# A change to a kernel

A Trainium2 kernel in Tile. Each change is traced through the code before it is run; then its result is given, and at the end why.

## The inputs

From the reference program:

~~~python
D_MODEL = 1024
BATCH = 1
SEQ = 256
DEPTH = 4
N_MIXERS = 3
PLE_DIM = 256
D_FF = 4 * D_MODEL
EPS = 1e-6
NEG_INF = -1e30
S5_GROUP = 16
S5_GROUPS = D_MODEL // S5_GROUP
S5_STATE = 64
S5_CHUNK = 128
FOX_HEADS = 16
FOX_HEAD_DIM = D_MODEL // FOX_HEADS
FOX_IN = 3 * D_MODEL + FOX_HEADS
Q_BLOCK = 128
GLA_HEADS = 4
GLA_KD = D_MODEL // 2
GLA_VD = D_MODEL
GLA_DK = GLA_KD // GLA_HEADS
GLA_DV = GLA_VD // GLA_HEADS
GLA_RANK = 16
GLA_GATE_NORM = 16.0
GLA_CHUNK = 64
GLA_IN = 2 * GLA_KD + 2 * GLA_VD + GLA_RANK
N_A = (DEPTH + 2) // 3
N_B = (DEPTH + 1) // 3
N_C = DEPTH // 3
kernel_name = "hybrid_s5_fox_gla_trunk"
_drawn_inputs = setup_inputs
def setup_inputs(seed: int = 0) -> dict:
    key = jax.random.key(seed)
    ks = iter(jax.random.split(key, 40))
    f32 = jnp.float32
    def nrm(shape, scale):
        return jax.random.normal(next(ks), shape, f32) * scale
    def gain(shape):
        return 1.0 + nrm(shape, 0.02)
    D = D_MODEL
    inputs = {}
    inputs['x'] = nrm((BATCH, SEQ, D), 1.0)
    inputs['p'] = nrm((DEPTH, BATCH, SEQ, PLE_DIM), 1.0)
    inputs['norm_mix'] = gain((DEPTH, D))
    inputs['norm_mlp'] = gain((DEPTH, D))
    inputs['norm_ple'] = gain((DEPTH, D))
    inputs['s5_w_in'] = nrm((N_A, D, D), D ** -0.5)
    inputs['s5_lam_re'] = -0.5 + nrm((N_A, S5_GROUPS, S5_STATE), 0.01)
    inputs['s5_lam_im'] = (math.pi * jnp.arange(S5_STATE, dtype=f32))[None, None, :] + nrm((N_A, S5_GROUPS, S5_STATE), 0.01)
    inputs['s5_log_dt'] = jax.random.uniform(next(ks), (N_A, S5_GROUPS), f32, minval=math.log(1e-3), maxval=math.log(1e-1))
    inputs['s5_b_re'] = nrm((N_A, S5_GROUPS, S5_STATE, S5_GROUP), (2 * S5_GROUP) ** -0.5)
    inputs['s5_b_im'] = nrm((N_A, S5_GROUPS, S5_STATE, S5_GROUP), (2 * S5_GROUP) ** -0.5)
    inputs['s5_c_re'] = nrm((N_A, S5_GROUPS, S5_GROUP, S5_STATE), (S5_STATE) ** -0.5)
    inputs['s5_c_im'] = nrm((N_A, S5_GROUPS, S5_GROUP, S5_STATE), (S5_STATE) ** -0.5)
    inputs['s5_d'] = nrm((N_A, D), 1.0)
    inputs['s5_w_glu'] = nrm((N_A, D, 2 * D), D ** -0.5)
    inputs['s5_w_out'] = nrm((N_A, D, D), D ** -0.5)
    inputs['fox_w_in'] = nrm((N_B, D, FOX_IN), D ** -0.5)
    inputs['fox_b_f'] = jax.random.uniform(next(ks), (N_B, FOX_HEADS), f32, minval=1.0, maxval=5.0)
    inputs['fox_w_out'] = nrm((N_B, D, D), D ** -0.5)
    inputs['gla_w_in'] = nrm((N_C, D, GLA_IN), D ** -0.5)
    inputs['gla_w_g2'] = nrm((N_C, GLA_RANK, GLA_KD), GLA_RANK ** -0.5)
    inputs['gla_b_g'] = nrm((N_C, GLA_KD), 0.1)
    inputs['gla_norm'] = gain((N_C, GLA_VD))
    inputs['gla_w_out'] = nrm((N_C, GLA_VD, D), GLA_VD ** -0.5)
    inputs['mlp_w1'] = nrm((DEPTH, D, D_FF), D ** -0.5)
    inputs['mlp_w2'] = nrm((DEPTH, D_FF, D), D_FF ** -0.5)
    inputs['ple_proj'] = nrm((DEPTH, PLE_DIM, D), PLE_DIM ** -0.5)
    inputs['ple_gate'] = nrm((DEPTH, D, D), D ** -0.5)
    inputs['final_norm'] = gain((D,))
    return inputs
def setup_inputs(seed=0):
    import zlib
    import numpy as np
    out = dict(_drawn_inputs(seed))
    spreads = {}
    factors = {'norm_mix': 3.358,
     'norm_ple': 8.0,
     's5_lam_re': 8.0,
     'gla_b_g': 4.121,
     'gla_norm': 8.0,
     'final_norm': 2.745}
    for name, (base, spread) in spreads.items():
        noise = np.random.default_rng([zlib.crc32(name.encode()), seed]).standard_normal(out[name].shape)
        drawn = base * np.exp(spread * noise) if base else spread * noise
        out[name] = __import__('jax').numpy.asarray(drawn.astype(out[name].dtype))
    for name, factor in factors.items():
        out[name] = (out[name] * factor).astype(out[name].dtype)
    return out
~~~

## The kernel

This version passes the check below. Parts that the changes do not touch are left out, as marked.

~~~python
import math
from contextlib import contextmanager, nullcontext
import concourse.bass as bass
import concourse.tile as tile
from concourse import mybir
from concourse.masks import make_identity
from concourse._compat import with_exitstack
F32 = mybir.dt.float32
F32R = mybir.dt.float32r
BF16 = mybir.dt.bfloat16
AF = mybir.ActivationFunctionType
ALU = mybir.AluOpType
AX = mybir.AxisListType
PSUM = bass.MemoryType.PSUM
T, D, FF, DEPTH = 256, 1024, 4096, 4
EPS = 1e-6
UK = 2
BUFS = {"raw": 3, "wh": 4, "wl": 4, "x4": 4, "m4": 6, "win": 1, "c4": 6, "qo": 2, "tm": 3, "s2": 10, "a2": 4, "wt": 4, "g2": 2, "bx": 1,
        "v1": 2, "acc": 3, "wk": 3, "po": 1, "mk": 1}
FIRST = """f0 C0 o0 C3 r0 z1 u0 r1 k0 i0 D6 r3 j2 w2 w3 R0 f1 C2 m0 C1 D7 x0 R1 D4 f3 P0 w6 d1 w4 K0 D5 o1 u1 k1 s0 r2 i1 e0 d0 w5 i3 R2 p0 y0 R3 f2 m1 p1 x1 t0 K1 o2
s1 u2 j3 d4 w7 u3 k2 e1 a0 i2 K2 l4 b0 m2 y1 d2 m3 o3 d5 t1 d3 x2 s2 e2 a1 P1 x3 l5 k3 b1 s3 e3 d7 y2 p2 t2 g2 K3 p3 l7 d6 y3 l6 a2 t3 g0 g3 b2 a3 b3 g1"""
PLAIN = "d0 d1 d2 d3".split()
LATER = """D0 D1 D2 c0 w0 C1 w1 u0 d0 F0 f0 n0 z0 q0 W2 m0 D3 C0 x0 D5 q1 F1 d1 w3 u1 D4 C2 s0 D7 e0 l1 f1 w4 m1 l0 D6 w5 u2 y0 x1 d2 F2 w6 s1 f2 v7 m2 g0 x2 q2 u3 P0
e1 p0 f3 d3 F3 a0 s2 y1 C3 p1 t1 m3 x3 e2 g1 b0 l3 d4 l2 y2 b1 s3 t2 l4 g2 a1 e3 P1 d6 p2 p3 d5 l6 l5 a2 q3 y3 t3 g3 d7 l7 b2 a3 b3"""
MLP = "f0 f1 f2 s00 f3 s10 s20 s30 s01 s11 f4 s21 f5 s31 f6 s40 f7 s50 s60 s70 s41 s51 s61 s71"
def _turn():
    import numpy as np
    left, parts = 2.0 * math.pi, []
    for bits in (12, 12, 24):
        m, e = math.frexp(left)
        c = math.ldexp(round(m * 2 ** bits), e - bits)
        parts.append(float(np.float32(c)))
        left -= parts[-1]
    return parts
TURN = _turn()
def drain(steps):
    while True:
        try:
            next(steps)
        except StopIteration as e:
            return e.value
class Trunk:
    def __init__(self, ctx, tc, A):
        self.tc, self.nc, self.A = tc, tc.nc, A
# ... lines 45 to 47 left out
        self.wp = pool("wp", bufs=4)
        self.sc = pool("sc", bufs=2)
        self.dram = pool("dram", bufs=1, space=bass.MemoryType.DRAM)
        self.sm = pool("sm", bufs=4)
        self.pp = pool("pp", bufs=4, space=PSUM)
# ... lines 53 to 55 left out
        P = 128
# ... lines 57 to 71 left out
        nc.gpsimd.memset(self.mean, 1.0 / D)
# ... lines 73 to 80 left out
        eyes = self.t2("eyes", (P, 64))
# ... lines 82 to 98 left out
    def in_order(self, *engines):
        traced = self.nc.cur_bb.bb.instructions
        before = traced[-1]
        yield
        start = next(k for k in reversed(range(len(traced))) if traced[k] is before) + 1
        for e in engines:
            last = None
            for i in [i for i in traced[start:] if i.engine == e]:
                if last is not None:
                    self.tc.add_manual_dep(i, last.name, mybir.DependencyInfo(mybir.DependencyClass.NoSync, mybir.DependencyReason.DATA), reason="in_order")
                last = i
    @contextmanager
    def held(self, until):
        traced = self.nc.cur_bb.bb.instructions
        before = traced[-1]
        yield
        start = next(k for k in reversed(range(len(traced))) if traced[k] is before) + 1
# ... lines 116 to 128 left out
    def t2(self, name, shape=(128, 512), dt=F32, tag="s2"):
        return self.sc.tile(list(shape), dt, name=name, tag=tag, bufs=BUFS[tag])
    def a2(self, name, shape=(128, 512), dt=F32):
        return self.t2(name, shape, dt, "a2")
    def g2(self, name, shape=(128, 512), dt=F32):
        return self.t2(name, shape, dt, "g2")
    def f2(self, name, shape=(128, 2, T), dt=F32):
        return self.t2(name, shape, dt, "s2")
    def t4(self, name, shape=(128, 1024), dt=F32, tag="m4"):
        return self.sc.tile(list(shape), dt, name=name, tag=tag, bufs=BUFS[tag])
    def small(self, name, shape, dt=F32, bufs=2):
        return self.sm.tile(list(shape), dt, name=name, bufs=bufs)
    def psum(self, shape=(128, 512), tag="wk"):
        return self.pp.tile(list(shape), F32, name=tag, tag=tag, bufs=BUFS[tag])
    def ktiles(self, name, n=8, tag="x4"):
        return [self.t4(name, (128, 2, 2, T), F32R, tag) for _ in range(n // 2)]
    def raw(self, src, nk, nc_):
        raw = self.wp.tile([128, nk, nc_], F32, name="raw", tag="raw", bufs=BUFS["raw"])
# ... lines 147 to 149 left out
    def parts(self, raw, scale=None):
        nc = self.nc
        hi, lo = (self.wp.tile(list(raw.shape), F32R, name=n, tag=t, bufs=BUFS[t]) for n, t in (("whi", "wh"), ("wlo", "wl")))
        if scale is None:
            nc.scalar.copy(hi, raw)
            with self.tc.issue_after(self.lo_after[0].ins) if self.lo_after else nullcontext():
                self.last_lo = nc.vector.tensor_tensor(lo, raw, hi.bitcast(F32), ALU.subtract)
        else:
            nc.scalar.mul(hi, raw, scale)
            nc.vector.scalar_tensor_tensor(lo, raw, scale, hi.bitcast(F32), ALU.mult, ALU.subtract)
        return hi, lo
    def unit(self, src, nk, nc_, scale=None):
        return self.parts(self.raw(src, nk, nc_), scale)
    def units(self, w, nk, cb, scale=None):
        for k in range(0, nk, UK):
            yield k, self.unit(w[k * 128:(k + UK) * 128, cb * 512:(cb + 1) * 512], UK, 512, scale)
    def col(self, ps, x, hi, lo, first, last):
        mm = self.nc.tensor.matmul
        mm(ps, hi, x[:, 0], start=first, stop=False, skip_group_check=True)
        mm(ps, hi, x[:, 1], start=False, stop=False, skip_group_check=True)
        self.last_mm = mm(ps, lo, x[:, 0], start=False, stop=last, skip_group_check=True)
    def dense(self, x, w, evac, cbs=(0, 1), scale=None, mid=None, tags=("acc", "acc")):
        nk = 2 * len(x)
        i = 0
        for cb in cbs:
            ps = [self.psum((128, 2, T), tags[cb % 2]) for _ in range(2)]
            for k0, (hi, lo) in self.units(w, nk, cb, scale):
                self.pairs(ps, x, hi, lo, k0, k0 == 0, k0 + UK == nk)
                if mid and i in mid:
                    mid[i]()
                i += 1
            for n in range(2):
                evac(cb * 2 + n, ps[n])
    def pairs(self, ps, x, hi, lo, k, first, last):
        for n in range(4):
            s = slice(n * 128, (n + 1) * 128)
            for i in range(UK):
                self.col(ps[n // 2][:, n % 2], x[(k + i) // 2][:, (k + i) % 2], hi[:, i, s], lo[:, i, s], first and i == n % 2 == 0,
                         last and i == UK - 1)
    def plain(self, ps, x, raw, first, last):
        for n in range(4):
            for i in range(UK):
                self.last_mm = self.nc.tensor.matmul(ps[n // 2][:, n % 2], raw[:, i, n * 128:(n + 1) * 128], x[:, i], start=first and i == n % 2 == 0,
                                                     stop=last and i == UK - 1, skip_group_check=True)
    def wide(self, ps, x, hi, lo, k, first, last):
        mm = self.nc.tensor.matmul
        for n in range(4):
            s = slice(n * 128, (n + 1) * 128)
            v = [x[(k + i) // 2][:, (k + i) % 2] for i in range(UK)]
            for i in range(UK):
                mm(ps[n], hi[:, i, s], v[i], start=first and i == 0, stop=False, skip_group_check=True)
            for i in range(UK):
                self.last_mm = mm(ps[n][:, 0], lo[:, i, s], v[i][:, 0], start=False, stop=last and i == UK - 1, skip_group_check=True)
    def banks(self, tags):
        return [self.psum((128, 2, T), t) for t in tags]
    def summed(self, dst, ps):
        for i, p in enumerate(ps):
            self.nc.scalar.copy(dst[:, i], p[:, 1])
            self.nc.vector.tensor_tensor(dst[:, i], p[:, 0], dst[:, i], ALU.add)
        return dst
    def rows(self, *args):
        drain(self.rows_by_unit(*args))
    def rows_by_unit(self, x, w, cb, evac):
        mm = self.nc.tensor.matmul
        nk = 2 * len(x)
        ps = [self.psum(tag="acc") for _ in range(2)]
        for k0, (hi, lo) in self.units(w, nk, cb):
            for half in range(2):
                t = slice(half * 128, (half + 1) * 128)
                for k in range(UK):
                    a = x[(k0 + k) // 2][:, (k0 + k) % 2]
                    mm(ps[half], a[:, 0, t], hi[:, k], start=k0 + k == 0, stop=False)
                    mm(ps[half], a[:, 0, t], lo[:, k], start=False, stop=False)
                    mm(ps[half], a[:, 1, t], hi[:, k], start=False, stop=k0 + k == nk - 1)
            yield
        for half in range(2):
            evac(half, ps[half])
# ... lines 227 to 229 left out
        raw = self.wp.tile([128, 4, 256], F32, name=tag, tag=tag, bufs=BUFS[tag])
        self.last_unit = self.nc.sync.dma_start(raw, w[i * 512:(i + 1) * 512, b * 256:(b + 1) * 256].rearrange("(k p) n -> p k n", p=128))
        return raw
    def split(self, src, hi, lo):
        self.nc.scalar.copy(hi, src)
        self.nc.vector.tensor_tensor(lo, src, hi.bitcast(F32), ALU.subtract)
    def split_T(self, src, dst, half, tag="wk"):
        ps = self.psum((128, 4, 128), tag)
        for j in range(4):
            self.nc.tensor.transpose(ps[:, j, :], src[:, j * 128:(j + 1) * 128], self.ident)
        t = slice(half * 128, (half + 1) * 128)
        for j in range(2):
            self.split(ps[:, 2 * j:2 * j + 2], dst[j][:, :, 0, t], dst[j][:, :, 1, t])
    def load(self, dst, src):
        if self.last_unit is None:
            return self.nc.sync.dma_start(dst, src)
        with self.tc.issue_after(self.last_unit.ins):
            return self.nc.sync.dma_start(dst, src)
    def out_proj(self, x, w):
# ... lines 249 to 265 stand in the diff
                    self.nc.vector.tensor_tensor(h, h, ps, ALU.add)
    def log_sigmoid(self, *pairs):
        nc = self.nc
        for y, e in pairs:
            nc.vector.scalar_tensor_tensor(e, y, -1.0, y, ALU.mult, ALU.min)
            nc.scalar.activation(e, e, AF.Exp)
        for y, e in pairs:
            nc.scalar.activation(e, e, AF.Ln, bias=1.0)
            nc.vector.scalar_tensor_tensor(y, y, 0.0, e, ALU.min, ALU.subtract)
    def squares(self):
        nc = self.nc
        acc = None
# ... lines 278 to 288 left out
        ps = self.psum((128, 2))
        for half in range(2):
# ... lines 291 to 293 left out
    def inverse_root(self, ps, power=-0.5):
# ... lines 295 to 302 left out
    def rstd(self, rows):
        nc = self.nc
        ps = self.psum((128, T))
        diag = self.t2("diag", (128, 2, 128))
        for half in range(2):
            nc.vector.tensor_scalar(diag[:, half], self.ident, rows[:, half:half + 1], None, ALU.mult)
        nc.tensor.matmul(ps, self.ones, diag.rearrange("p h t -> p (h t)"), start=True, stop=True)
        r = self.small("rstd", (128, T))
        nc.scalar.copy(r, ps)
        return r
    def scaled(self, row):
        nc = self.nc
        x = self.ktiles("x")
        for k in range(8):
            g = self.gains[:, row, k:k + 1]
            hi, lo = (x[k // 2][:, k % 2, i] for i in range(2))
            nc.scalar.activation(hi, self.H[k], AF.Identity, scale=g)
            nc.vector.scalar_tensor_tensor(lo, self.H[k], g, hi.bitcast(F32), ALU.mult, ALU.subtract)
        return x
    def mlp(self, l):
        nc, A = self.nc, self.A
# ... lines 324 to 327 left out
        def first(c):
            s[c] = self.ktiles("s", 2, "m4") + self.ktiles("s", 2, "c4")
# ... lines 330 to 332 left out
            for n in range(2):
                v = self.summed(self.t2("relu", (128, 2, T)), ps[2 * n:2 * n + 2])
                nc.vector.scalar_tensor_tensor(v, v, 0.0, v, ALU.max, ALU.mult)
                self.split(v, s[c][n][:, :, 0], s[c][n][:, :, 1])
        def second(c, cb):
            nonlocal y
            slim = c > 3 and cb == 1
            if c % 4 == 0:
                y = self.banks(["wk", "wk"] if slim else [("acc", "wk")[cb]] * 3 + ["po"])
            for k, (hi, lo) in self.units(A["mlp_w2"][l][c * 512:(c + 1) * 512], 4, cb):
                first, last = c % 4 == k == 0, c % 4 == 3 and k == 2
                if slim:
                    self.pairs(y, s[c], hi, lo, k, first, last)
                else:
                    self.wide(y, s[c], hi, lo, k, first, last)
            if c % 4 == 3:
                for n in range(2):
                    t = self.t2("y", (128, 2, T))
                    v = y[n] if slim else self.summed(t, y[2 * n:2 * n + 2])
                    nc.vector.tensor_tensor(t, v, r2.unsqueeze(1).broadcast_to([128, 2, T]), ALU.mult)
                    h = self.HH[cb * 2 + n]
                    nc.vector.tensor_tensor(h, h, t, ALU.add)
        def further():
            if self.ahead is not None:
                with self.tc.issue_after(self.last_unit.ins), self.tc.issue_after(self.last_lo.ins), self.tc.issue_after(self.last_mm.ins):
                    next(self.ahead, None)
        for i, step in enumerate(MLP.split()):
            c = int(step[1])
            if step[0] == "f":
                first(c)
                if c == 1:
                    rows = self.rstd_rows(sq, -1)
                if c == 2:
                    r2 = self.rstd(rows)
            else:
                second(c, int(step[2]))
            if i and i < 16:
                further()
    def ple_proj(self, l):
        nc, A = self.nc, self.A
        raw = self.a2("praw", (128, 2, T))
        self.load(raw, A["pT"][l].rearrange("(k p) t -> p k t", p=128))
        x = self.ktiles("p", 2, "c4")
        self.split(raw, x[0][:, :, 0], x[0][:, :, 1])
        out = [self.t4("pp", (128, 2, 2, T)) for _ in range(2)]
        self.dense(x, A["ple_proj"][l], lambda n, ps: nc.scalar.copy(out[n // 2][:, n % 2], ps))
        return [out[n // 2][:, n % 2] for n in range(4)]
    def plain_ple_proj(self, l, raws):
        nc = self.nc
        out = self.pp_done[l] = []
        for raw in raws:
            t = self.t4("pp", (128, 2, 2, T))
            for i in range(2):
# ... lines 386 to 390 left out
                nc.scalar.copy(t[:, i], ps)
                out.append(t[:, i])
                yield
    def ple(self, l):
        nc, A = self.nc, self.A
        pp = self.pp_done.pop(l, None) or self.ple_proj(l)
# ... lines 397 to 399 left out
        def rows():
            v["rows"] = self.rstd_rows(sq)
        def rstd():
            v["r"] = self.rstd(v["rows"])
        def gate(n, ps):
            z = self.t2("z", (128, 2, T))
# ... lines 406 to 410 left out
        self.dense(x, A["ple_gate"][l], gate, mid={1: rows, 2: rstd}, tags=("acc", "wk"))
    def side(self, x, w, out):
        nc = self.nc
        raw = self.t2("sraw", (128, 8, 16))
        self.load(raw, w)
        hl = self.t2("shl", (128, 2, 8, 16), F32R)
        self.split(raw, hl[:, 0], hl[:, 1])
        ps = self.psum((16, T))
        for k in range(8):
            self.col(ps, x[k // 2][:, k % 2], hl[:, 0, k], hl[:, 1, k], k == 0, k == 7)
        nc.scalar.copy(out, ps)
        return out
    def fox(self, l):
        nc, A = self.nc, self.A
# ... lines 425 to 429 left out
        f, e = (self.small(n, (NH, T), bufs=1) for n in ("w1", "w2"))
        rows = self.rstd_rows(sq)
        self.masks()
        r = self.rstd(rows)
# ... lines 434 to 436 left out
        self.log_sigmoid((f, e))
        cf = self.a2("cf", (NH, 2, T))
        nc.gpsimd.memset(e, 1.0)
        nc.vector.tensor_tensor_scan(cf[:, 0], e, f, 0.0, ALU.mult, ALU.add)
        nc.vector.tensor_scalar(cf[:, 1], cf[:, 0], -1.0, None, ALU.mult)
        qk = [[self.t4("aug", (128, 2, 2, T)) for _ in range(4)] for i in range(2)]
        def augmented(i):
            def evac(n, ps):
                t = qk[i][n]
                nc.gpsimd.memset(t[HD:HD + 2], 1.0)
                nc.sync.dma_start(t[HD + 1 - i:HD + 2 - i].rearrange("x a b t -> x (a b) t"), cf[4 * n:4 * n + 4, 1 - i])
# ... lines 448 to 454 stand in the diff
            s = self.t2("s", (128, g, n * 128))
            for i, h in enumerate(heads):
                q, k = (qk[j][cb * 2 + h // 4][0:HD + 2, h // 2 % 2, h % 2] for j in range(2))
                nc.tensor.matmul(ps[:, i], q[:, half * 128:(half + 1) * 128], k[:, :n * 128], start=True, stop=True)
            for i in range(g):
                nc.vector.tensor_tensor_reduce(s[:, i], ps[:, i], self.far[:, T - n * 128:], 1.0, 3.0e38, ALU.add, ALU.min, m[:, i:i + 1])
                nc.scalar.activation(s[:, i], s[:, i], AF.Exp, bias=m[:, i:i + 1], scale=-1.0, accum_out=z[:, i:i + 1])
            rz = self.small("rz", [128, 4], bufs=3)
# ... lines 463 to 475 stand in the diff
                for i, h in enumerate(heads):
# ... lines 477 to 500 stand in the diff
        x = self.scaled(l)
        sq = self.squares()
        bg = self.small("bg", [128, NH], bufs=1)
        self.load(bg, A["gla_bg"])
        gn = self.t4("gn", (128, 2, 512), tag="wt")
        self.load(gn.rearrange("x b n -> x (b n)"), A["gla_norm"].partition_broadcast(128))
        wg2 = self.a2("wg2")
        self.load(wg2[0:16], A["gla_w_g2"])
        rows = self.rstd_rows(sq)
        r = self.rstd(rows)
        gl = self.side(x, A["gla_wg"], self.small("w1", (16, T), bufs=1))
        nc.vector.tensor_tensor(gl, gl, r[0:16], ALU.mult)
        y, e, cum = (self.t4(n, (128, NH, T)) for n in ("gy", "ge", "cum"))
# ... lines 514 to 518 left out
        keep = self.small("w2", (128, 4, 64), bufs=1)
# ... lines 520 to 524 left out
        last = chunks(cum)[:, :, :, 63:64]
        kd = self.small("kd", [128, NH, 4, 1])
        nc.scalar.activation(kd, last, AF.Exp, scale=1.0 / 16.0)
        e1, e2, e3 = (self.t4(n, (128, NH, T)) for n in ("e1", "e2", "e3"))
        for h in range(NH):
            nc.scalar.activation(e1[:, h], cum[:, h], AF.Exp, scale=1.0 / 16.0)
            nc.scalar.activation(e2[:, h], cum[:, h], AF.Exp, scale=-1.0 / 16.0)
            c = slice(h, h + 1)
            nc.gpsimd.tensor_tensor(chunks(e3)[:, c], last[:, c].broadcast_to([128, 1, 4, 64]), chunks(cum)[:, c], ALU.subtract)
            nc.scalar.activation(e3[:, h], e3[:, h], AF.Exp, scale=1.0 / 16.0)
            for e in (e1, e2, e3):
                nc.gpsimd.tensor_tensor(e[:, h], e[:, h], r, ALU.mult)
        v = [self.t4("v", (128, 2, 512), tag="c4") for half in range(2)]
        v = [[t[:, b] for b in range(2)] for t in v]
        for b in range(2):
            self.rows(x, A["gla_w_in"], 2 + b, lambda half, ps: nc.scalar.activation(v[half][b], ps, AF.Identity, scale=rows[:, half:half + 1]))
# ... lines 541 to 543 left out
        ku = [self.a2("ku") for _ in range(2)]
        def key(n, ps):
# ... lines 546 to 549 left out
            pt = self.psum((128, 2, 2, 128))
            for half in range(2):
                for i in range(2):
                    nc.tensor.transpose(pt[:, half, i], e3[:, 2 * n + i, half * 128:(half + 1) * 128], self.ident)
                nc.scalar.copy(ku[half].rearrange("p (h k) -> p h k", h=NH)[:, 2 * n:2 * n + 2], pt[:, half])
        self.dense(x, A["gla_w_in"], query, (0,))
        self.dense(x, A["gla_w_in"], key, (1,), tags=("acc", "wk"))
        state = [self.a2("state", (128, 2, DV)) for b in range(2)]
        oT = self.ktiles("o")
        sr = [self.t4("silu", (128, 2, 512), tag="c4") for b in range(2)]
        def silu(b):
            return self.rows_by_unit(x, A["gla_w_in"], 4 + b, lambda half, ps: nc.scalar.activation(sr[b][:, half], ps, AF.Silu, scale=rows[:, half:half + 1]))
        gates = (_ for b in range(2) for _ in silu(b))
        def scores(half):
# ... lines 564 to 569 left out
            at = self.t2("att", (128, NH, 64))
# ... lines 571 to 573 left out
        def inside(half):
            po = [self.psum((128, 2, DV)) for b in range(2)]
            for b in range(2):
                for hh in range(2):
                    for c in range(2):
                        cs = slice(c * 64, (c + 1) * 64)
                        nc.tensor.matmul(po[b][cs, hh, :], att[half][cs, 2 * b + hh, :], v[half][b][cs, hh * DV:(hh + 1) * DV], start=hh == 0,
                                         stop=half == c == 0, skip_group_check=True)
            return po
        def update(half, b, tags):
            pu = [self.psum((128, 2, DV), tag) for tag in tags]
            for hh in range(2):
                h = 2 * b + hh
                for c, p in enumerate(pu):
# ... lines 588 to 596 left out
        def across(half, c, po):
            ts = slice(half * 128 + c * 64, half * 128 + (c + 1) * 64)
            for b in range(2):
                for hh in range(2):
                    nc.tensor.matmul(po[b][c * 64:(c + 1) * 64, hh, :], e1[:, 2 * b + hh, ts], state[b][:, hh, :], start=False, stop=hh == 1,
                                     skip_group_check=True)
        def outcomes(po):
            os = []
            for b in range(2):
                ss = self.small("oss", [128, 2])
                for hh in range(2):
                    junk = self.sc.tile([128, DV], BF16, name="junk", tag="junk", bufs=1)
                    nc.scalar.activation(junk, po[b][:, hh, :], AF.Square, accum_out=ss[:, hh:hh + 1])
                nc.gpsimd.tensor_scalar(ss, ss, 1.0 / DV, EPS, ALU.mult, ALU.add)
                nc.gpsimd.tensor_tensor(ss, ss, self.mhalf.broadcast_to([128, 2]), ALU.pow)
                o = self.t2("o", (128, 2, DV))
                for hh in range(2):
                    nc.vector.scalar_tensor_tensor(o[:, hh, :], po[b][:, hh, :], ss[:, hh:hh + 1], gn[:, b, hh * DV:(hh + 1) * DV], ALU.mult, ALU.mult)
                os.append(o.rearrange("p h d -> p (h d)"))
            return os
        def turn(half, b):
            nc.vector.tensor_tensor(sr[b][:, half], sr[b][:, half], os[half][b], ALU.mult)
            self.split_T(sr[b][:, half], oT[b * 2:b * 2 + 2], half)
        more = lambda: next(gates, None)
        with self.in_order(mybir.EngineType.PE):
# ... lines 622 to 624 left out
            pus = [update(0, 0, ("mk", "po"))]
            advance(0, 0, 0, pus[0][0])
            po = inside(0)
            pus.append(update(0, 1, ("wk", "mk")))
            advance(0, 1, 0, pus[1][0])
            more()
            across(0, 1, po)
            for b in range(2):
                advance(0, b, 1, pus[b][1])
            os = [outcomes(po)]
            more()
            pus = [update(1, b, (t,))[0] for b, t in enumerate(("mk", "po"))]
            po = inside(1)
            across(1, 0, po)
            for b in range(2):
                advance(1, b, 0, pus[b])
            more()
            across(1, 1, po)
            os.append(outcomes(po))
            more()
            turn(0, 0)
            more()
            turn(1, 0)
            more()
            more()
# ... lines 650 to 656 stand in the diff
        V.tensor_tensor(tmp, c, d, ALU.mult)
        V.tensor_tensor(dst, dst, tmp, op)
    def s5_load(self, j):
        lam = self.small("lam", [128, 3, 32], bufs=1)
        self.load(lam, self.A["s5_lam"][j])
        return lam
    def s5_scalars(self, j, late=False):
        nc = self.nc
        V = nc.vector
        lam = self.lam if self.lam is not None else self.s5_load(j)
        self.lam = None
        lr, li, ld = (lam[:, i, :] for i in range(3))
        sd = self.small("sd", [128, 8], bufs=1)
        (nc.sync if late else nc.gpsimd).dma_start(sd, self.A["s5_dT"][j])
# ... lines 671 to 676 left out
        if not late:
# ... lines 678 to 687 left out
        yield
        nc.scalar.activation(sh, th, AF.Sin, scale=0.5)
        V.tensor_scalar(t, th, -1.0, None, ALU.mult)
        yield
        tt(t, t, th, ALU.min)
        nc.scalar.activation(ch, t, AF.Sin, scale=0.5, bias=self.halfpi)
        yield
# ... lines 695 to 698 left out
        F = self.small("powers", [128, 2, 4, 32], bufs=1)
# ... lines 700 to 708 left out
        are, aim = power(1)
# ... lines 710 to 713 left out
        yield
        if not late:
# ... lines 716 to 730 left out
        yield
        a1, a2 = (tuple(blocks(x) for x in power(m)) for m in (1, 2))
        cmul(g(1), g(0), a1, 4, 8)
        yield
        cmul(gs(2, 4), gs(0, 2), tuple(x.unsqueeze(1).broadcast_to([128, 2, 4, 8]) for x in a2), 2, 4, 8)
        cmul(g(4), g(2), a2, 4, 8)
        yield
        rots = {}
        if late:
            yield from self.s5_circle(rots, sn, cs, t, cmul)
# ... lines 741 to 748 left out
    def s5_circle(self, rots, sn, cs, t, cmul):
# ... lines 750 to 755 left out
        c2, s2 = new("c2"), new("s2x")
# ... lines 757 to 759 left out
        tt(s2, t, cs, ALU.mult)
        V.tensor_scalar(s2, s2, -1.0, None, ALU.mult)
        V.tensor_scalar(t, s2, -2.0, None, ALU.mult)
        tt(t, t, s2, ALU.mult)
        V.tensor_scalar(F1[:, 0, :, 0], t, 1.0, None, ALU.add)
        V.tensor_scalar(t, s2, 2.0, None, ALU.mult)
        tt(F1[:, 1, :, 0], t, c2, ALU.mult)
        at = lambda f, a, b: tuple(x[:, :, a:b] for x in ri(f))
        rep = lambda f, a, n: tuple(x[:, :, a:a + 1].broadcast_to([128, 32, n]) for x in ri(f))
        for m in (1, 2, 4):
            yield
# ... lines 771 to 775 left out
        yield
        cmul(at(F8, 2, 3), at(F8, 1, 2), at(F8, 1, 2), 32, 1)
        cmul(at(F8, 3, 5), at(F8, 1, 3), rep(F8, 2, 2), 32, 2)
        yield
        cmul(at(F8, 5, 8), at(F8, 1, 4), rep(F8, 4, 3), 32, 3)
        rots.update(F1=F1, F8=by_pair)
    def s5_steps(self, th, k, t):
# ... lines 783 to 790 left out
        steps, base = base[:, 64:80].rearrange("x (i k) -> x i k", i=2), base[:, 0:64].rearrange("x (i p) -> x i p", i=2)
        for m in range(8):
            for i in range(2):
                self.nc.gpsimd.memset(steps[:, i, m:m + 1], float(m + 1 - i))
# ... lines 795 to 798 left out
        tt(turns, base.unsqueeze(3).broadcast_to([128, 2, 32, 8]), steps.unsqueeze(2).broadcast_to([128, 2, 32, 8]), ALU.mult)
# ... lines 800 to 803 left out
    def s5_table(self, j, F):
        nc = self.nc
        ps = self.psum((128, 2, 128), "mk")
# ... lines 807 to 810 left out
        nc.scalar.copy(ct.rearrange("x i g n -> x i (g n)"), ps)
# ... lines 812 to 817 left out
    def s5_spread(self, b):
        out = []
        for i in range(2):
# ... lines 821 to 824 left out
            out.append(ps.rearrange("x (h k) -> x h k", h=2))
        return out
    def s5_pick(self, b):
        self.pick = self.t2("pick", (128, 8, 64))
        nc, v = self.nc, self.ident.rearrange("x (s p) -> x p s", p=32)[:, b * 8:(b + 1) * 8]
        nc.scalar.copy(self.pick.rearrange("x p (c s) -> x p c s", s=4), v.unsqueeze(2).broadcast_to([128, 8, 16, 4]))
    def s5_fetch_in(self, j, b, pin=lambda x: x):
        bT = self.t4("bT", (128, 2, 512), tag="wt")
        pin(self.nc.gpsimd.dma_start(bT, self.A["s5_bT"][j, b]))
        return bT.rearrange("x i (h k) -> x i h k", h=2)
    def s5_fetch_powers(self, tab, b, pin=lambda x: x):
        cf = self.t4("coef", (128, 2, 2, 256), tag="wt")
# ... lines 837 to 845 left out
    def s5_in(self, b, bT, cf, ahead=False):
        nc = self.nc
        if not ahead:
            w = [self.wp.tile([128, 2, 8, 64], F32, name=n, tag=n, bufs=BUFS[n]) for n in ("wh", "wl")]
# ... lines 850 to 855 left out
        win = self.t4("win", (128, 2, 8, 64), tag="c4")
# ... lines 857 to 860 left out
        yield
        self.two(w[1], bT[:, 0], cf[1], bT[:, 1], cf[0], ALU.add, t[1])
        self.keep(b, 0, win, ahead)
    def s5_rot(self, q, b, ahead=False):
        nc = self.nc
        ps = slice(b * 8, b * 8 + 8)
        rot = self.t4("rot", (128, 8, 2, 64), tag="c4" if ahead else "m4")
# ... lines 868 to 872 left out
        yield
# ... lines 874 to 876 left out
    def s5_turns(self, q, b):
        nc = self.nc
        rot = self.t4("rot", (128, 8, 2, 64), tag="m4")
# ... lines 880 to 885 left out
        nc.scalar.activation(s, y[:, 0], AF.Sin, scale=math.pi)
        nc.scalar.activation(c, y[:, 1], AF.Sin, scale=-math.pi, bias=self.halfpi)
        yield
        nc.vector.scalar_tensor_tensor(c, s, 2.0, c, ALU.mult, ALU.mult)
        nc.scalar.activation(s, s, AF.Square, scale=math.sqrt(2.0))
        nc.scalar.activation(s, s, AF.Identity, scale=-1.0, bias=1.0)
        return rot
    def s5_rot(self, q, b, ahead=False):
        nc = self.nc
        ps = slice(b * 8, b * 8 + 8)
        rot = self.t4("rot", (128, 8, 2, 64), tag="c4" if ahead else "m4")
# ... lines 897 to 901 left out
        yield
# ... lines 903 to 907 left out
    def s5_way_out(self, q, b, bc, ahead=False):
        nc = self.nc
        ps = slice(b * 8, b * 8 + 8)
# ... lines 911 to 913 left out
        for i, t in enumerate((Q, other)):
            nc.vector.tensor_tensor(t.rearrange("x i m p c -> x (i m) p c"), bc[:, 2 + i].unsqueeze(1).broadcast_to([128, 10, 8, 16]), pw, ALU.mult)
        yield
# ... lines 917 to 921 left out
        yield
        bx = self.t2("bx", (128, 2, 8, 2, 16), tag="bx")
        for g in range(2):
            nc.scalar.activation(bx[:, 0, :, g, :], bc[:, 0], AF.Identity, scale=self.blk[:, g:g + 1])
            nc.scalar.activation(bx[:, 1, :, g, :], bc[:, 1], AF.Identity, scale=self.nblk[:, g:g + 1])
        dd = q["d"][:, 2 * b:2 * b + 2]
        return out, qo, bx, dd
    def s5_inside(self, b, out, qo, bx, dd, ahead=False):
        nc = self.nc
        pk = self.psum((128, 2, 4, 16), "mk")
        rows = [slice(32 * r, 32 * r + 32) for r in range(4)]
        for h in range(2):
            for i in range(2):
                for r in range(4):
                    p = 2 * r + h
                    nc.tensor.matmul(pk[rows[r], h], bx[:, i, p].rearrange("x g c -> x (g c)"), qo[i][:, 0:4, p, :],
                                     start=h == i == 0, stop=False, skip_group_check=True)
        for r in range(4):
            nc.tensor.matmul(pk[rows[r], :, 0, :], self.ident[rows[r], rows[r]], dd[rows[r]], start=False, stop=True, skip_group_check=True)
        kk = self.t2("kk", (128, 2, 64))
        nc.scalar.copy(kk, pk.rearrange("x h l c -> x h (l c)"))
# ... lines 943 to 945 left out
        for r in range(4):
            queue = nc.gpsimd if ahead else (nc.scalar, nc.sync)[r % 2]
            queue.dma_start(to[:, r * 128:(r + 1) * 128], kk[rows[r]].rearrange("x h e -> x (h e)"))
# ... lines 949 to 962 left out
    def keep(self, b, i, t, ahead, at=0):
# ... lines 964 to 967 left out
    def s5_inputs(self, u):
        U = self.t2("U", (128, 4, 2, 64))
# ... lines 970 to 973 left out
    def s5_scale(self, rows):
        nc = self.nc
        spread = self.t2("diag", (128, 2, 32))
        for half in range(2):
            self.last_spread = nc.vector.tensor_scalar(spread[:, half], self.fours, rows[:, half:half + 1], None, ALU.mult)
        ps = self.psum((128, 64))
        nc.tensor.matmul(ps, self.fourth.rearrange("x a s -> x (a s)"), spread.rearrange("x h j -> x (h j)"), start=True, stop=True)
        r = self.small("rstd", (128, T))[:, 0:64]
        self.last_scale = nc.scalar.copy(r, ps)
        return r
    def s5_inputs_turned(self, U):
        V = self.t2("V", (128, 4, 64), tag="v1")
        for g in range(2):
            self.nc.scalar.copy(V[g * 64:(g + 1) * 64], U[(1 - g) * 64:(2 - g) * 64, 1])
        return U, V
    def s5_way_in(self, U, win):
        xs = [self.psum((128, 2, 4, 64)) for _ in range(2)]
        gs = [slice(g * 64, (g + 1) * 64) for g in range(2)]
        for ri in range(2):
            for p in range(4):
                for i, w in enumerate(win[ri]):
# ... lines 995 to 999 left out
    def s5_states(self, xs, rot, d0):
        V = self.nc.vector
        R, P, W = (self.t4(n, (128, 2, 8, 64), tag="c4") for n in ("R", "P", "W"))
        for h, (t, px) in enumerate(zip((P, W), xs)):
# ... lines 1004 to 1012 left out
    def s5_turned(self, R, P, W, rot, split):
# ... lines 1014 to 1018 left out
        if split:
# ... lines 1020 to 1028 left out
    def s5_outputs(self, us, terms, out, tm):
        nc = self.nc
        py = [self.psum((128, 4, 64), tag) for tag in ("mk", "po")]
        gs = [slice(g * 64, (g + 1) * 64) for g in range(2)]
        parts = [(t[n], out[i]) for n in range(len(terms[0])) for i, t in enumerate(terms)]
        for n in range(-1, len(parts)):
            for p in range(4):
                for h in range(2):
                    for g in range(2):
                        q, r = 4 * h + p, gs[g ^ h]
                        x, w = (us[0][r, 0, p] if h == 0 else us[1][r, p], tm[r, q]) if n < 0 else (parts[n][0][r, q], parts[n][1][r, :, q])
# ... lines 1040 to 1050 left out
    def s5_ahead(self, l):
# ... lines 1052 to 1059 left out
        parts = None
        for b in range(4):
# ... lines 1062 to 1069 left out
            parts = yield from self.s5_way_out(q, b, bc, ahead=True)
# ... lines 1071 to 1075 left out
    def s5(self, l):
        nc, A = self.nc, self.A
        E = mybir.EngineType
        first = self.kept is None
        steps = self.s5_start(l)
        with nullcontext() if first else self.in_order(E.PE, E.DVE, E.Activation):
            gT, last = steps()
# ... lines 1083 to 1092 left out
    def s5_start(self, l):
        nc, A = self.nc, self.A
        j = l // 3
        first = self.kept is None
        w_in, w_glu = A["s5_w_in"][j], A["s5_w_glu"][j]
        v = {}
        us, parts, rots, ins, outs, xs, states, Gs, units, bcs, bTs = ({} for _ in range(11))
# ... lines 1100 to 1116 left out
        def D(i):
            with behind("x", -1) if i > 3 else nullcontext():
                units["h", i] = self.half(w_in, i)
        def w(i, between=None):
# ... lines 1121 to 1131 left out
        def u(b):
            t = self.t2("u", (128, 4, 2, 64))
            last = nc.scalar.copy(t.rearrange("x s k j -> x k j s"), us[b].rearrange("x k (j s) -> x k j s", s=4))
# ... lines 1135 to 1155 left out
        def f(b):
            if first:
                bT = bTs[b] if b in bTs else self.s5_fetch_in(j, b, self.tc.keep_in_program_order)
                cf = self.s5_fetch_powers(self.tab, b, self.tc.keep_in_program_order) if b else None
                parts[b] = bT, cf if b else self.s5_spread(b)
            else:
                rots[b] = (fetch(b, 1, (128, 8, 2, 64), "m4"),)
# ... lines 1163 to 1177 left out
        def i(b):
            ins[b] = drain(self.s5_in(b, *parts[b]))
# ... lines 1180 to 1206 left out
            v["last"] = nc.vector.tensor_tensor(lo, Gs[b], hi.bitcast(F32), ALU.subtract)
# ... lines 1208 to 1235 left out
        steps = dict(m=m, F=F, R=R, C=C, K=K, v=lambda i: w(i, lambda: t(0)), W=lambda i: w(i, lambda: z(1)), D=D, w=w, u=u, c=c, n=n, z=z, f=f, j=j_, q=q_, r=r, i=i, o=o, k=k, x=x_, s=s, e=e, y=y, t=t, g=g, P=P, p=p, d=d, l=ahead, a=lambda b: gate(0, b),
                     b=lambda b: gate(1, b))
        def run(order):
            for step in order.split():
                steps[step[0]](int(step[1]))
            return gT, v.get("last")
# ... lines 1242 to 1244 left out
        if first:
# ... lines 1246 to 1263 left out
            with self.in_order(mybir.EngineType.Activation, mybir.EngineType.PE):
# ... lines 1265 to 1278 left out
                def between():
                    next(scalars)
                    next(scalars)
                    sq.append(scaled(3))
# ... lines 1283 to 1288 left out
                with self.in_order(mybir.EngineType.DVE):
                    gT, last = run(FIRST)
# ... lines 1291 to 1325 left out
        for half in range(2):
# ... lines 1327 to 1335 left out
def trunk_kernel(ctx, tc, A, out, plan=None):
# ... lines 1337 to 1381 left out
def kernel(**inputs):
# ... lines 1383 to 1386 left out
    A = {k: nc.dram_tensor(k, v.shape, mybir.dt.from_np(v.dtype), kind="ExternalInput").ap() for k, v in arrays.items()}
# ... lines 1388 to 1392 left out
~~~

## The check

Each version is built for the chip and then run in the instruction-level simulator with its race detector on. The run must end, and the outputs must be finite and agree with the reference within bounds. A version can fail by a data race, a semaphore race, a deadlock, NaN or inf, wrong values, a read of memory that it has not written, or a refusal by the build. The simulator fills memory that was never written with NaN and refuses most reads of bytes that still belong to an earlier tile. Tile gives a tile its slot at its first write; tiles of one tag take their slots in the order in which the code first writes them, while other ready work may be reordered; a deadlock over slots is found when the kernel is built.

## Change 1, to the kernel above

~~~diff
--- before.py
+++ after.py
@@ -249,17 +249,15 @@
         def evac(n, ps):
             self.nc.vector.tensor_tensor(self.HH[n], self.HH[n], ps, ALU.add)
         self.dense(x, w, evac, tags=("acc", "wk"))
-    def late_out_proj(self, x, w, late, before):
-        early = [k for k in range(4) if k not in late]
-        order = [(cb, k) for ks in (early, late) for cb in range(2) for k in ks]
+    def late_out_proj(self, x, w, ready, between):
+        order = [(cb, k) for ks in ready for cb in range(2) for k in ks]
         banks = {}
         for i, (cb, k) in enumerate(order):
-            if i == 2 * len(early):
-                before()
             if cb not in banks:
                 banks[cb] = self.banks(("acc", "wk" if cb else "acc"))
             hi, lo = self.unit(w[k * 256:(k + 1) * 256, cb * 512:(cb + 1) * 512], UK, 512)
             self.pairs(banks[cb], x, hi, lo, 2 * k, k == 0, k == 3)
+            between(i)
             if k == 3:
                 for n, ps in enumerate(banks[cb]):
                     h = self.HH[2 * cb + n]
@@ -448,7 +446,7 @@
                 for h in range(2):
                     nc.vector.tensor_tensor(t[0:HD, :, h], ps[h * HD:(h + 1) * HD], r[0:HD].unsqueeze(1).broadcast_to([HD, 2, T]), ALU.mult)
             return evac
-        def weights(cb, half, heads):
+        def weights(cb, half, heads, pT):
             n, g = half + 1, len(heads)
             ps = self.psum((128, g, n * 128))
             m, z = self.small("m", [128, 4], bufs=3), self.small("z", [128, 4], bufs=3)
@@ -463,13 +461,14 @@
             nc.vector.reciprocal(rz[:, :g], z[:, :g])
             for i in range(g):
                 nc.vector.tensor_scalar(s[:, i], s[:, i], rz[:, i:i + 1], None, ALU.mult)
+            yield
             pt = self.psum((128, g, n, 128), "mk")
             for i in range(g):
                 for kb in range(n):
                     nc.tensor.transpose(pt[:, i, kb], s[:, i, kb * 128:(kb + 1) * 128], self.ident)
-            pT = self.t2("pT", (128, g, n, 128))
-            nc.scalar.copy(pT, pt)
-            return pT
+            pT.append(self.t2("pT", (128, g, n, 128)))
+            nc.scalar.copy(pT[-1], pt)
+            yield
         def values(v, po, half, heads, pT):
             n = half + 1
             for kb in range(n):
@@ -477,24 +476,42 @@
                     nc.tensor.matmul(po[(h % 2) * HD:(h % 2 + 1) * HD, h // 2 % 2, half * 128:(half + 1) * 128],
                                      v[:, kb, h * HD:(h + 1) * HD], pT[:, i, kb], start=kb == 0, stop=kb == n - 1)
         o = self.ktiles("o")
-        for cb in range(2):
-            self.dense(x, A["fox_w_in"][:, 0:D], augmented(0), (cb,), -0.125)
-            self.dense(x, A["fox_w_in"][:, D:2 * D], augmented(1), (cb,))
-            v = self.t4("v", (128, 2, 512), tag="c4")
-            for quad in range(2):
-                hs = list(range(quad * 4, quad * 4 + 4))
-                parts = [(0, hs), (1, hs[:2]), (1, hs[2:])]
-                pT = [weights(cb, *p) for p in parts]
-                if quad == 0:
-                    self.rows(x, A["fox_w_in"][:, 2 * D:], cb, lambda half, ps: nc.scalar.activation(v[:, half], ps, AF.Identity, scale=rows[:, half:half + 1]))
+        w_in = A["fox_w_in"]
+        def quad(cb, q):
+            hs = list(range(q * 4, q * 4 + 4))
+            parts, pT = [(0, hs), (1, hs[:2]), (1, hs[2:])], []
+            steps = [weights(cb, *p, pT) for p in parts]
+            def outcome():
                 po = self.psum((128, 2, T), "po")
-                def outcome(v=v, po=po, parts=parts, pT=pT, d=o[cb * 2 + quad]):
-                    for i, p in enumerate(parts):
-                        values(v, po, *p, pT[i])
-                    self.split(po, d[:, :, 0], d[:, :, 1])
-                if cb + quad < 2:
-                    outcome()
-        self.late_out_proj(o, A["fox_w_out"], [3], outcome)
+                for i, p in enumerate(parts):
+                    values(v[cb], po, *p, pT[i])
+                d = o[cb * 2 + q]
+                self.split(po, d[:, :, 0], d[:, :, 1])
+            return [lambda i=i: next(steps[i]) for i in (0, 1, 2, 0, 1, 2)] + [outcome]
+        def value_rows(cb):
+            v[cb] = self.t4("v", (128, 2, 512), tag="c4")
+            return self.rows_by_unit(x, w_in[:, 2 * D:], cb, lambda half, ps: nc.scalar.activation(v[cb][:, half], ps, AF.Identity, scale=rows[:, half:half + 1]))
+        v = [None, None]
+        self.dense(x, w_in[:, 0:D], augmented(0), (0,), -0.125)
+        self.dense(x, w_in[:, D:2 * D], augmented(1), (0,))
+        with self.in_order(mybir.EngineType.PE):
+            for cb in range(2):
+                s0, s1, s2, t0, t1, t2, first = quad(cb, 0)
+                u0, u1, u2, w0, w1, w2, second = quad(cb, 1)
+                steps = value_rows(cb)
+                for hooks in ((s0, s1, s2), (), (t0, u0), (t1, u1)):
+                    next(steps)
+                    for f in hooks:
+                        f()
+                for _ in steps:
+                    pass
+                mid = {0: (t2, u2), 1: (first, w0), 2: (w1,), 3: (w2,), 4: (second,)}
+                run = lambda i: [f() for f in mid.get(i, ())]
+                if cb == 0:
+                    self.dense(x, w_in[:, 0:D], augmented(0), (1,), -0.125, {i: lambda i=i: run(i) for i in range(4)})
+                    self.dense(x, w_in[:, D:2 * D], augmented(1), (1,), None, {0: second})
+                else:
+                    self.late_out_proj(o, A["fox_w_out"], [[0, 1], [2], [3]], run)
     def gla(self, l):
         nc, A = self.nc, self.A
         NH, DK, DV = 4, 128, 256
@@ -650,7 +667,7 @@
         def last():
             for half in range(2):
                 turn(half, 1)
-        self.late_out_proj(oT, A["gla_w_out"], [2, 3], last)
+        self.late_out_proj(oT, A["gla_w_out"], [[0, 1], [2, 3]], lambda i: last() if i == 3 else None)
     def two(self, dst, a, b, c, d, op, tmp):
         V = self.nc.vector
         V.tensor_tensor(dst, a, b, ALU.mult)
~~~

### Trace

1. The diff, hunk by hunk.
 - `late_out_proj`: takes `ready` groups and a `between(i)` hook after each unit. Tags `acc`, `wk`, `raw`, `wh`, `wl`.
 - `weights`: becomes a generator with two yields. First stage `wk` PSUM, `m`/`z`/`rz`, tile `s` (tag `s2`). Second stage `mk` PSUM, tile `pT` (tag `s2`).
 - Main body of `fox`: `quad`, `outcome` (tag `po`, writes `o`), `value_rows` (tag `c4`, two `acc`), all of it under `in_order(PE)` from the value rows on.
 - `gla`: call site in the new form.

2. `gla` call. `[[0, 1], [2, 3]]` gives (0,0),(0,1),(1,0),(1,1),(0,2),(0,3),(1,2),(1,3). The old code called `before()` at i = 4, ahead of the unit; the new one calls `last()` after the pairs of i = 3. No instruction lies between these two points except the `k == 3` test, which is false at k = 1. The traced order is the same, so this closes.

3. `late_out_proj` in `fox`. `[[0, 1], [2], [3]]` gives (0,0),(0,1),(1,0),(1,1),(0,2),(1,2),(0,3),(1,3). `pairs` at k reads `x[k]`, here `o[k]`. With cb = 1, `first` (i = 1) writes `o[2]`, read at i = 4; `second` (i = 4) writes `o[3]`, read at i = 6. `start` falls on k = 0 and `stop` on k = 3. Every read follows its write in the trace; closed.

4. Generator protocol. `quad` returns seven callables: stages 0, 1, 2, then 0, 1, 2 again, then `outcome`. Each generator gets exactly two `next` calls and has two yields, so no StopIteration escapes. `pT.append` runs in order 0, 1, 2, matching `enumerate(parts)`. `rows_by_unit` with nk = 8 and UK = 2 yields four times, as many as the tuples of hooks; `for _ in steps` then runs its `evac`, which fills `v[cb]` before `first`. The loop variable `f` rebinds the forget-gate tile's name, but the printed later code reads `cf`. Names close.

5. PSUM tags `wk`, `mk`, `acc` (3, 1, 3). Each `wk` score tile is consumed by the reduce in its own stage. Each `mk` tile is consumed by `nc.scalar.copy(pT[-1], pt)`. `acc` holds two for the value rows, two for a dense, and three in `late_out_proj` plus one `wk`. No later-traced reader holds these across the next allocation; they close.

6. Tag `s2` (10). Order per cb: s, s, s, pT0, s', pT1, s', pT2, s', pT0', pT1', pT2'. At most six need to stay live at once, and the tag has ten slots. It closes on its own traced order, apart from whatever `po` or `o` may hold up. `m`, `z`, `rz` (3) are finished inside one stage.

7. Tags `x4` and `po`. `ktiles` defaults to `x4` and builds `n // 2` = 4 tiles. `BUFS` has `"x4": 4`. `scaled` makes `x = self.ktiles("x")`, four tiles; `fox` then has `o = self.ktiles("o")`, four more under the same tag. The line producing `x` in `fox` is left out; the printed producer of such tiles is `scaled`, and `dense` and `side` read eight k-blocks from four two-block tiles. So `x` fills all four slots, and `o[0]` can be first written only when an `x` tile has no reader left.

8. Question: do readers of `x` remain after `first` of cb = 0? `first` runs after unit 1 of `self.dense(x, w_in[:, 0:D], augmented(0), (1,), ...)`. Units 2 and 3 of that dense, all four units of the `w_in[:, D:2 * D]` dense, and all four units of `value_rows(1)` still read `x`. The last read of `x[0]` is unit 0 of `value_rows(1)`; of `x[3]`, unit 3. So no `x4` slot is free when `self.split(po, d[:, :, 0], d[:, :, 1])` for `o[0]` is traced. That split must be delayed.

9. Question: can it be delayed? It runs on ScalarE and VectorE, which this block does not chain, so the split alone may slip past later PE work. The (0,0) value matmuls write the `po` tile without touching `o`, so PE proceeds through `w0`, `w1`, `w2` and the rest of the Q dense. What stays held is the `po` bank, because both instructions of the split read it: `nc.scalar.copy(hi, src)` and the subtract.

10. Next on `po`: the K dense runs unit 0 and then `{0: second}`. `second` does `po = self.psum((128, 2, T), "po")`, and `BUFS` has `"po": 1`. Its first value matmul needs the only `po` slot. The chain:
 - value matmul of `second` (cb = 0) waits for release of the (0,0) `po`;
 - that release waits for the split into `o[0]`;
 - that split waits for an `x4` slot, hence for a last reader of `x`, at the earliest in unit 0 of `value_rows(1)`;
 - those matmuls stand on PE after the value matmul of `second`.

11. Does anything let PE pass? `in_order` walks `traced[start:]` for the engine and does `self.tc.add_manual_dep(i, last.name, ...)` for every PE instruction against the one before it. The `with` covers both cb iterations, so units 1 to 3 of the K dense and `value_rows(1)` depend on the blocked matmul. The cycle closes.

12. Comparison with the removed loop. It too traced `outcome()` for (0,0) and (0,1) before the cb = 1 denses, with the same `x4` and `po` counts, but had no PE chain there. The scheduler could put cb = 1's matmuls ahead of the second `po` group, then free `x`, then split. The new `with` takes that freedom away. In `gla`, `turn(0, 0)` also writes `oT` before further `more()` reads of `x` under a PE chain, but it writes only `oT[0]` and `oT[1]`, and the six `more()` calls before it hold the last reads of `x[0]` and `x[1]`; besides, its transposes use `wk` with three banks, and even two delayed splits fit; neither carries over to `first` of cb = 0 with one `po` bank.

13. Weighing. Hooks, indices, accumulation flags and the other tags hold. The slot cycle among `po` (1), `x4` (4) and the PE chain does not depend on timing: every schedule honouring the added edges meets it. The build is expected to find it before any data is computed. The remaining doubt is the left-out line that makes `x`. The forecast is a deadlock over slots.

Verdict before the run: it deadlocks (chance of passing: 6 in 100).

### Result

The version deadlocked.

~~~text
DeadlockException: Deadlock detected!
Tile bc_7135 (needed by I-7136, InstDMACopy from kernel.py::861) is waiting for a slot of tag 'g2' of pool 'sc' (bufs=2); all of that tag's slots are held by bc_3588, bc_6546.
Tile bx_7123 (needed by I-7124, InstActivation from kernel.py::942) is waiting for a slot of tag 'bx' (without tag= or offset=, a tile's tag is its name) of pool 'sc' (bufs=1); all of that tag's slots are held by bx_6534.
Tile bT_7128 (needed by I-7129, InstDMACopy from kernel.py::850) is waiting for a slot of tag 'wt' of pool 'sc' (bufs=4); all of that tag's slots are held by bT_3581, bT_6539, coef_3583, coef_6541.
Tile o_4512 (needed by I-5049, InstTensorCopy from kernel.py::234) is waiting for a slot of tag 'x4' of pool 'sc' (bufs=4); all of that tag's slots are held by x_4404, x_4405, x_4406, x_4407.
Tile po_5172 (needed by I-5173, InstMatmult from kernel.py::476) is waiting for a slot of tag 'po' (without tag= or offset=, a tile's tag is its name) of pool 'pp' (bufs=1); all of that tag's slots are held by po_5036.
Tile whi_5358 (needed by I-5360, InstTensorCopy from kernel.py::154) is waiting for a slot of tag 'wh' of pool 'wp' (bufs=4); all of that tag's slots are held by whi_5189, whi_5219, whi_5249, whi_5290.
Tile raw_5464 (needed by I-5465, InstDMACopy from kernel.py::148) is waiting for a slot of tag 'raw' (without tag= or offset=, a tile's tag is its name) of pool 'wp' (bufs=3); all of that tag's slots are held by raw_5356, raw_5374, raw_5421.
If the tiles on a line above must be live at the same time, raise bufs= for their tag or give some of them another tag.
  line 1406, in kernel: with tile.TileContext(nc, schedule_with_timeline_sim=True) as tc:
~~~

## Trying a fix

Steps 7 to 11 found it: `o_4512` waits in `x4` behind `x_4404` to `x_4407`, `po_5172` waits behind `po_5036`. `BUFS` fills all eight PSUM banks, so the repair takes the cb = 0 outputs out of `x4`; `c4` has equal-sized tiles.

~~~diff
--- before.py
+++ after.py
@@ -476,5 +476,5 @@
                     nc.tensor.matmul(po[(h % 2) * HD:(h % 2 + 1) * HD, h // 2 % 2, half * 128:(half + 1) * 128],
                                      v[:, kb, h * HD:(h + 1) * HD], pT[:, i, kb], start=kb == 0, stop=kb == n - 1)
-        o = self.ktiles("o")
+        o = self.ktiles("o", 4, "c4") + self.ktiles("o", 4)
         w_in = A["fox_w_in"]
         def quad(cb, q):
~~~

`o[0]` and `o[1]` no longer wait for `x`, so each split frees `po` before the next value matmul. `o[2]` and `o[3]` are written after `value_rows(1)` has read all of `x`. In `c4` the two `v` tiles and these two need at most four of six slots, with no added space. The risk is a `c4` tile of `s5_ahead`, whose lines are partly left out, held across `fox`; two spare slots should absorb that. Chance of passing: 84 in 100.

The patched version passed the check.

The run confirms that the patched version builds and passes, though it was not run on a chip. The patch cures the fault for the check: `o[0]` and `o[1]` no longer need slots that `x` holds, and no `add_manual_dep` edge is added. It gives up two of the six `c4` slots, so a later `c4` tile may have to wait. The forecast's risk about `s5_ahead` rested on left-out lines and did not occur. In `gla`, `oT = self.ktiles("o")` keeps the same request under a PE chain and passed untouched.

## Why change 1 failed

The deciding rule is that a write whose slot only later instructions of a pinned engine release must not hold up an instruction that stands before them on that engine. Here the write into `o[0]` holds up the first value matmul of `second`, through the one `po` slot. It comes from the edges that `in_order` adds, from `"x4": 4` and `"po": 1`, and from the message. The same `x4` request stands in the passing kernel, where the absence of a PE chain protected it: later matmuls could overtake the blocked ones and release `x`.

On a chip. The build stops while the instructions are being ordered, so no program exists and nothing reaches a chip.

The trace in hindsight. The forecast was right, and by the real cause. Steps 8 to 11 decided it, and they hold. Step 7 rested on a left-out line for the producer of `x`; the message settles that doubt by naming `x` tiles as holders of all four slots. Step 12's account of the removed loop agrees with the printed code and the earlier pass. Its remark on `gla`, that "two delayed splits fit", leans partly on left-out lines; the patched version leaves that code as change 1 had it and passed, which agrees with the remark without proving its reason. No second fault showed.

To carry over. When a change pins one engine to traced order, check for each tile written inside the pinned block whether its slot is freed only by later instructions of that engine. If so, check whether anything on that engine before those instructions waits for the write, either for its data or for a slot of a tile that the delayed write still reads. Without any wait for the write, those through the tag's order of first writes or through another pinned engine included, the delay closes no such cycle.
